# Moving the last gate projection (gd1) from the first attention half into the second, with its own accumulation buffer and later gate spills

A Trainium2 kernel in raw Bass, reviewed for correctness before it was run.

## The reference

~~~python
import math
import jax, jax.numpy as jnp
from jax import lax
import numpy as np
D_MODEL = 1024
BATCH = 1
SEQ = 128
DEPTH = 1
DEC_BATCH = 1
DEC_SEQ = 512
PAST_LEN = 256
GRID_W = 64
RET_HEADS = 4
RET_KD = D_MODEL // 8
RET_VD = D_MODEL // 4
RET_CHUNK = 128
DIFF_HEADS = 8
DIFF_HD = D_MODEL // 16
Q_BLOCK = 128
ROPE_BASE = 10000.0
N_GROUPS = 4
EXPERTS_PER_GROUP = 8
N_EXPERTS = N_GROUPS * EXPERTS_PER_GROUP
EXPERT_TOP_K = 2
EXPERT_FF = D_MODEL // 4
NORM_EPS = 1e-6
RET_QK_W = RET_HEADS * RET_KD
RET_V_W = RET_HEADS * RET_VD
DIFF_QK_W = DIFF_HEADS * 2 * DIFF_HD
DIFF_V_W = DIFF_HEADS * 2 * DIFF_HD
IN_WIDTHS = (RET_QK_W, RET_QK_W, RET_V_W, RET_V_W, DIFF_QK_W, DIFF_QK_W, DIFF_V_W, D_MODEL, D_MODEL)
IN_SPLITS = tuple(sum(IN_WIDTHS[:i + 1]) for i in range(len(IN_WIDTHS) - 1))
IN_W = sum(IN_WIDTHS)
kernel_name = 'hybrid_retention_diffattn_hmoe_diffusion_step'
F32 = jnp.float32
def rmsnorm(x, g):
    xf = x.astype(F32)
    y = xf * lax.rsqrt(jnp.mean(xf * xf, axis=-1, keepdims=True) + NORM_EPS)
    return (y * g.astype(F32)).astype(x.dtype)
def head_groupnorm(o, g):
    B, T = o.shape[0], o.shape[1]
    mu = jnp.mean(o, axis=-1, keepdims=True)
    d = o - mu
    y = d * lax.rsqrt(jnp.mean(d * d, axis=-1, keepdims=True) + NORM_EPS)
    return y.reshape(B, T, -1) * g.astype(F32)
def axial_rope(x):
    T, dh = x.shape[1], x.shape[-1]
    n_rows = T // GRID_W
    row = jnp.repeat(jnp.arange(n_rows), GRID_W).astype(F32)
    col = jnp.tile(jnp.arange(GRID_W), n_rows).astype(F32)
    axis_dim = dh // 2
    n_freq = axis_dim // 2
    inv = ROPE_BASE ** (-jnp.arange(n_freq, dtype=F32) / n_freq)
    def rot(part, pos):
        ang = pos[:, None] * inv[None, :]
        cos = jnp.cos(ang)[None, :, None, None, :]
        sin = jnp.sin(ang)[None, :, None, None, :]
        p1, p2 = part[..., :n_freq], part[..., n_freq:]
        return jnp.concatenate([p1 * cos - p2 * sin, p1 * sin + p2 * cos], axis=-1)
    xf = x.astype(F32)
    out = jnp.concatenate([rot(xf[..., :axis_dim], row), rot(xf[..., axis_dim:], col)], axis=-1)
    return out.astype(x.dtype)
def retention_chunkwise(q, k, v, log_gamma, s0):
    B, T, H, _ = q.shape
    dv = v.shape[-1]
    n = T // RET_CHUNK
    lg = log_gamma.astype(F32)
    pos = jnp.arange(RET_CHUNK, dtype=F32)
    rel = pos[:, None] - pos[None, :]
    intra = jnp.where(rel >= 0, jnp.exp(lg[:, None, None] * jnp.maximum(rel, 0.0)), 0.0)
    q_dec = jnp.exp(lg[:, None] * (pos + 1.0))[None]
    k_dec = jnp.exp(lg[:, None] * (RET_CHUNK - 1.0 - pos))[None]
    c_dec = jnp.exp(lg * RET_CHUNK)[None, :, None, None]
    def to_chunks(a):
        return a.astype(F32).reshape(B, n, RET_CHUNK, H, a.shape[-1]).swapaxes(0, 1)
    def step(s, qkv):
        qc, kc, vc = qkv
        scores = jnp.einsum('bihd,bjhd->bhij', qc, kc) * intra
        o = (jnp.einsum('bhij,bjhe->bihe', scores, vc)
             + jnp.einsum('bihd,bhi,bhde->bihe', qc, jnp.broadcast_to(q_dec, (B, H, RET_CHUNK)), s))
        s = c_dec * s + jnp.einsum('bjhd,bhj,bjhe->bhde', kc, jnp.broadcast_to(k_dec, (B, H, RET_CHUNK)), vc)
        return s, o
    s_final, o = lax.scan(step, s0.astype(F32), (to_chunks(q), to_chunks(k), to_chunks(v)))
    return o.swapaxes(0, 1).reshape(B, T, H, dv), s_final
def diff_attention(q, k, v, lam):
    B, Tq, H, _, dh = q.shape
    nb = Tq // Q_BLOCK
    qb = q.reshape(B, nb, Q_BLOCK, H, 2, dh).swapaxes(0, 1)
    vf = v.astype(F32)
    scale = dh ** -0.5
    def block(qblk):
        s = jnp.einsum('bqhcd,bkhcd->bchqk', qblk, k).astype(F32) * scale
        p = jax.nn.softmax(s, axis=-1)
        a = p[:, 0] - lam * p[:, 1]
        return jnp.einsum('bhqk,bkhe->bqhe', a, vf)
    o = lax.map(block, qb)
    return o.swapaxes(0, 1).reshape(B, Tq, H, v.shape[-1])
def mixer(h, ctx, lam, lam_init, w_in, lg_f, lg_b, ret_norm_g, subln_g, w_ret_o, w_diff_o, w_o):
    B, T, _ = h.shape
    rq, rk, rv, rg, dq, dk, dv, gr, gd = jnp.split(h @ w_in, IN_SPLITS, axis=-1)
    rq = rq.reshape(B, T, RET_HEADS, RET_KD)
    rk = rk.reshape(B, T, RET_HEADS, RET_KD) * (RET_KD ** -0.5)
    rv = rv.reshape(B, T, RET_HEADS, RET_VD)
    dq = dq.reshape(B, T, DIFF_HEADS, 2, DIFF_HD)
    dk = dk.reshape(B, T, DIFF_HEADS, 2, DIFF_HD)
    dv = dv.reshape(B, T, DIFF_HEADS, 2 * DIFF_HD)
    if ctx is None:
        s0_f = jnp.zeros((B, RET_HEADS, RET_KD, RET_VD), F32)
        s0_b = s0_f
        q_att, k_att, v_att = dq, dk, dv
    else:
        ctx_k, ctx_v, s0_f, s0_b = ctx
        q_att = axial_rope(dq)
        k_att = jnp.concatenate([axial_rope(dk), ctx_k.astype(dk.dtype)], axis=1)
        v_att = jnp.concatenate([dv, ctx_v.astype(dv.dtype)], axis=1)
    o_f, s_f = retention_chunkwise(rq, rk, rv, lg_f, s0_f)
    o_b, s_b = retention_chunkwise(rq[:, ::-1], rk[:, ::-1], rv[:, ::-1], lg_b, s0_b)
    o_r = head_groupnorm(o_f + o_b[:, ::-1], ret_norm_g)
    ret_out = (jax.nn.silu(rg.astype(F32)) * o_r).astype(h.dtype) @ w_ret_o
    o_d = diff_attention(q_att, k_att, v_att, lam)
    o_d = (o_d * lax.rsqrt(jnp.mean(o_d * o_d, axis=-1, keepdims=True) + NORM_EPS)
           * subln_g.astype(F32) * (1.0 - lam_init))
    diff_out = o_d.reshape(B, T, DIFF_V_W).astype(h.dtype) @ w_diff_o
    merged = jax.nn.sigmoid(gr) * ret_out + jax.nn.sigmoid(gd) * diff_out
    return merged @ w_o, dk, dv, s_f, s_b
def hier_moe(h, rgw, rgb, rew, reb, wg, wu, wd):
    B, T, D = h.shape
    hf = h.reshape(B * T, D)
    p_grp = jax.nn.softmax((hf @ rgw + rgb).astype(F32), axis=-1)
    p_top, g_idx = lax.top_k(p_grp, 1)
    e_logits = (hf @ rew + reb).astype(F32).reshape(-1, N_GROUPS, EXPERTS_PER_GROUP)
    e_logits = jnp.take_along_axis(e_logits, g_idx[:, :, None], axis=1)[:, 0]
    e_top, e_idx = lax.top_k(jax.nn.softmax(e_logits, axis=-1), EXPERT_TOP_K)
    w = p_top * e_top / jnp.sum(e_top, axis=-1, keepdims=True)
    gidx = g_idx * EXPERTS_PER_GROUP + e_idx
    combine = jnp.einsum('nk,nke->ne', w, jax.nn.one_hot(gidx, N_EXPERTS, dtype=F32))
    a = jax.nn.silu(jnp.einsum('nd,edf->nef', hf, wg)) * jnp.einsum('nd,edf->nef', hf, wu)
    y = jnp.einsum('nef,efd->nd', a * combine[:, :, None].astype(a.dtype), wd)
    return y.reshape(B, T, D)
def trunk_layer(x, mod, ctx, lam, lam_init, n1, n2, w_in, lg_f, lg_b, ret_norm_g, subln_g,
                w_ret_o, w_diff_o, w_o, rgw, rgb, rew, reb, wg, wu, wd):
    sh1, sc1, g1, sh2, sc2, g2 = jnp.split(mod, 6, axis=-1)
    h = rmsnorm(x, n1) * (1.0 + sc1) + sh1
    mix, k_c, v_c, s_f, s_b = mixer(h, ctx, lam, lam_init, w_in, lg_f, lg_b, ret_norm_g, subln_g,
                                    w_ret_o, w_diff_o, w_o)
    x = x + g1 * mix
    h2 = rmsnorm(x, n2) * (1.0 + sc2) + sh2
    x = x + g2 * hier_moe(h2, rgw, rgb, rew, reb, wg, wu, wd)
    return x, k_c, v_c, s_f, s_b
def setup_inputs(seed: int = 0) -> dict:
    key = jax.random.key(seed)
    ks = jax.random.split(key, 32)
    def nrm(k, shape, s):
        return jax.random.normal(k, shape, F32) * s
    base_logit = jnp.log(2.0 ** (5.0 + jnp.arange(RET_HEADS, dtype=F32)) - 1.0)
    return {
        'x_prompt': nrm(ks[0], (BATCH, SEQ, D_MODEL), 1.0),
        'x_sample': nrm(ks[1], (DEC_BATCH, DEC_SEQ, D_MODEL), 1.0),
        'cache_diff_k': nrm(ks[2], (DEC_BATCH, DEPTH, PAST_LEN, DIFF_HEADS, 2, DIFF_HD), 1.0),
        'cache_diff_v': nrm(ks[3], (DEC_BATCH, DEPTH, PAST_LEN, DIFF_HEADS, 2 * DIFF_HD), 1.0),
        'state_ret_fwd': nrm(ks[4], (DEC_BATCH, DEPTH, RET_HEADS, RET_KD, RET_VD), 0.5),
        'state_ret_bwd': nrm(ks[5], (DEC_BATCH, DEPTH, RET_HEADS, RET_KD, RET_VD), 0.5),
        'c': nrm(ks[6], (DEC_BATCH, D_MODEL), 1.0),
        'c_ctx': nrm(ks[7], (D_MODEL,), 1.0),
        'w_ada': nrm(ks[8], (DEPTH, D_MODEL, 6 * D_MODEL), 0.5 * D_MODEL ** -0.5),
        'b_ada': nrm(ks[9], (DEPTH, 6 * D_MODEL), 0.01),
        'norm1_g': 1.0 + nrm(ks[10], (DEPTH, D_MODEL), 0.01),
        'norm2_g': 1.0 + nrm(ks[11], (DEPTH, D_MODEL), 0.01),
        'w_in': nrm(ks[12], (DEPTH, D_MODEL, IN_W), D_MODEL ** -0.5),
        'ret_decay_fwd': base_logit[None] + nrm(ks[13], (DEPTH, RET_HEADS), 0.1),
        'ret_decay_bwd': base_logit[None] + nrm(ks[14], (DEPTH, RET_HEADS), 0.1),
        'ret_norm_g': 1.0 + nrm(ks[15], (DEPTH, RET_V_W), 0.01),
        'diff_lambda_q1': nrm(ks[16], (DEPTH, DIFF_HD), 0.1),
        'diff_lambda_k1': nrm(ks[17], (DEPTH, DIFF_HD), 0.1),
        'diff_lambda_q2': nrm(ks[18], (DEPTH, DIFF_HD), 0.1),
        'diff_lambda_k2': nrm(ks[19], (DEPTH, DIFF_HD), 0.1),
        'diff_subln_g': 1.0 + nrm(ks[20], (DEPTH, 2 * DIFF_HD), 0.01),
        'w_ret_o': nrm(ks[21], (DEPTH, RET_V_W, D_MODEL), RET_V_W ** -0.5),
        'w_diff_o': nrm(ks[22], (DEPTH, DIFF_V_W, D_MODEL), DIFF_V_W ** -0.5),
        'w_o': nrm(ks[23], (DEPTH, D_MODEL, D_MODEL), D_MODEL ** -0.5),
        'router_group_w': nrm(ks[24], (DEPTH, D_MODEL, N_GROUPS), D_MODEL ** -0.5),
        'router_group_b': nrm(ks[25], (DEPTH, N_GROUPS), 0.01),
        'router_expert_w': nrm(ks[26], (DEPTH, D_MODEL, N_EXPERTS), D_MODEL ** -0.5),
        'router_expert_b': nrm(ks[27], (DEPTH, N_EXPERTS), 0.01),
        'moe_w_gate': nrm(ks[28], (DEPTH, N_EXPERTS, D_MODEL, EXPERT_FF), D_MODEL ** -0.5),
        'moe_w_up': nrm(ks[29], (DEPTH, N_EXPERTS, D_MODEL, EXPERT_FF), D_MODEL ** -0.5),
        'moe_w_down': nrm(ks[30], (DEPTH, N_EXPERTS, EXPERT_FF, D_MODEL), EXPERT_FF ** -0.5),
        'final_norm_g': 1.0 + nrm(ks[31], (D_MODEL,), 0.01),
    }
def reference(x_prompt, x_sample, cache_diff_k, cache_diff_v, state_ret_fwd, state_ret_bwd, c, c_ctx,
              w_ada, b_ada, norm1_g, norm2_g, w_in, ret_decay_fwd, ret_decay_bwd, ret_norm_g,
              diff_lambda_q1, diff_lambda_k1, diff_lambda_q2, diff_lambda_k2, diff_subln_g,
              w_ret_o, w_diff_o, w_o, router_group_w, router_group_b, router_expert_w, router_expert_b,
              moe_w_gate, moe_w_up, moe_w_down, final_norm_g):
    xp, xs = x_prompt, x_sample
    silu_ctx = jax.nn.silu(c_ctx)
    silu_c = jax.nn.silu(c)
    ks_l, vs_l, sf_l, sb_l = [], [], [], []
    for l in range(DEPTH):
        lam_init = 0.8 - 0.6 * math.exp(-0.3 * l)
        lam = (jnp.exp(jnp.sum(diff_lambda_q1[l].astype(F32) * diff_lambda_k1[l].astype(F32)))
               - jnp.exp(jnp.sum(diff_lambda_q2[l].astype(F32) * diff_lambda_k2[l].astype(F32))) + lam_init)
        lg_f = jax.nn.log_sigmoid(ret_decay_fwd[l].astype(F32))
        lg_b = jax.nn.log_sigmoid(ret_decay_bwd[l].astype(F32))
        shared = (lam, lam_init, norm1_g[l], norm2_g[l], w_in[l], lg_f, lg_b, ret_norm_g[l], diff_subln_g[l],
                  w_ret_o[l], w_diff_o[l], w_o[l], router_group_w[l], router_group_b[l],
                  router_expert_w[l], router_expert_b[l], moe_w_gate[l], moe_w_up[l], moe_w_down[l])
        mod_p = silu_ctx @ w_ada[l] + b_ada[l]
        mod_s = (silu_c @ w_ada[l] + b_ada[l])[:, None, :]
        xp, k_c, v_c, s_f, s_b = trunk_layer(xp, mod_p, None, *shared)
        ks_l.append(k_c)
        vs_l.append(v_c)
        sf_l.append(s_f.astype(xp.dtype))
        sb_l.append(s_b.astype(xp.dtype))
        ctx = (cache_diff_k[:, l], cache_diff_v[:, l], state_ret_fwd[:, l], state_ret_bwd[:, l])
        xs, _, _, _, _ = trunk_layer(xs, mod_s, ctx, *shared)
    y_prompt = rmsnorm(xp, final_norm_g)
    y_sample = rmsnorm(xs, final_norm_g)
    new_diff_k = jnp.stack(ks_l, axis=1)
    new_diff_v = jnp.stack(vs_l, axis=1)
    new_ret_fwd = jnp.stack(sf_l, axis=1)
    new_ret_bwd = jnp.stack(sb_l, axis=1)
    return (y_prompt, y_sample, new_diff_k, new_diff_v, new_ret_fwd, new_ret_bwd)
_drawn_inputs = setup_inputs
def setup_inputs(seed=0):
    import zlib
    import numpy as np
    out = dict(_drawn_inputs(seed))
    spreads = {}
    factors = {'state_ret_fwd': 3.983,
     'state_ret_bwd': 4.076,
     'norm1_g': 4.864,
     'norm2_g': 6.699,
     'ret_norm_g': 8.0,
     'diff_lambda_q1': 3.787,
     'diff_lambda_q2': 4.562,
     'diff_lambda_k2': 3.753,
     'diff_subln_g': 8.0,
     'router_group_b': 8.0,
     'router_expert_b': 8.0,
     'final_norm_g': 5.79}
    for name, (base, spread) in spreads.items():
        noise = np.random.default_rng([zlib.crc32(name.encode()), seed]).standard_normal(out[name].shape)
        drawn = base * np.exp(spread * noise) if base else spread * noise
        out[name] = __import__('jax').numpy.asarray(drawn.astype(out[name].dtype))
    for name, factor in factors.items():
        out[name] = (out[name] * factor).astype(out[name].dtype)
    return out
~~~

## The kernel before

This version passed the check below.

Parts that the change does not touch are left out, as marked.

~~~python
from contextlib import ExitStack
import numpy as np
import concourse.bass as bass
from concourse import mybir
F32 = mybir.dt.float32
F32R = mybir.dt.float32r
BF16 = mybir.dt.bfloat16
I32 = mybir.dt.int32
U32 = mybir.dt.uint32
ALU = mybir.AluOpType
ACT = mybir.ActivationFunctionType
AXX = mybir.AxisListType.X
P = 128
D = 1024
KC = D // P
HK = KC // 2
NT = 5
PT = NT - 1
N512 = 512
N256 = 256
RH, RK, RV = 4, 128, 256
AH, DH = 8, 64
CTX = 256
KEYS = 512 + CTX
GRP, EPG, NE, FF = 4, 8, 32, 256
BLK = 64
PAIRS = NE // 2
OVER = 20
SLOTS = (NE + OVER) * BLK
NPAIR = (NE + OVER) // 2
NOWHERE = 4096
EPS = 1e-6
BIG = 1e30
def host_constants():
# ... lines 35 to 67 left out
    tile, choice = np.tile(np.arange(NT), 2)[None, :], np.repeat(np.arange(2), NT)[None, :]
# ... lines 69 to 79 left out
def build(nc, a, o, coff, roff, nconst, nroute):
    ctx = ExitStack()
    with ctx:
        sem_names = {}
        def sem(name):
            s = ctx.enter_context(nc.semaphore(name))
            sem_names[name] = s
            return s
        def sb(name, shape, dt=F32):
            return ctx.enter_context(nc.sbuf_tensor(name, shape, dt))
        KB = 256
# ... lines 91 to 95 left out
        def split_at(name, kb, k, n, dt=F32R):
            return nc.alloc_sbuf_tensor_at(name, [P, k, n], dt, offset=arena_base + int(kb * 1024))
        def tiles(kb, t, n):
            return at(kb, t * n).rearrange("p (t n) -> p t n", t=t)
        setup_n = coff["ident"][0]
        const, const0 = sb("const", [P, nconst - setup_n]), at(20, setup_n)
        def C(k):
            lo, hi = coff[k]
            return const0[:, lo:hi] if lo < setup_n else const[:, lo - setup_n:hi - setup_n]
        dq, dk, dv = tiles(0, NT, N512), tiles(10, NT, N512), tiles(20, NT, N512)
        rq, rk = tiles(30, NT, N512), tiles(40, NT, N512)
        ctx_k, ctx_v = tiles(30, 2, N512), tiles(34, 2, N512)
        gate_t, gate_p = tiles(38, 2, N512), tiles(42, 2, N512)
        rope_t = tiles(82, 4, 256)
        w_raw = [split_at(f"w_loaded{i}", kb, HK, N512, F32)[:] for i, kb in enumerate((86, 102, 138))]
        w_lo = [split_at(f"w_low{i}", kb, HK, N512) for i, kb in enumerate((86, 102, 138))]
        w_hi = [split_at(f"w_high{i}", kb, HK, N512) for i, kb in enumerate((94, 110, 146))]
        w_buf = lambda i: i if i < 3 else (i - 3) % 2
        w_turn = lambda i: 1 if i < 3 else (i - 3) // 2 + 2
        left = {}
        for kind, whole_kb, high_kb in (("h", 158, 118), ("o", 138, 118), ("od", 118, 178), ("m", 178, 138)):
            left[kind] = (split_at(kind + "_whole", whole_kb, NT, D, F32), split_at(kind + "_high", high_kb, NT, D),
                          split_at(kind + "_low", whole_kb, NT, D))
        rv, gd_t = tiles(138, NT, D), tiles(138, NT, D)
        xn = tiles(0, NT, D)
        merge = tiles(158, NT, D)
        od = tiles(178, NT, D)
        gate_sum = od[:, :, N512:D]
        states_b = tiles(178, 4, D)
        ret = tiles(178, NT, D)
        state_f, state_out = at(50, D), tiles(54, 2, D)
        rqT, rkT = at(62, N512), at(64, N512)
        qf, qb = at(66, N512), at(68, N512)
        sm, ks = at(70, N512), tiles(72, 2, N512)
        square_t = at(76, D)
        qT = [at(50 + 2.5 * i, N512 + P) for i in range(2)]
        kT = [at(58 + 3.5 * i, KEYS + P) for i in range(2)]
        probs = at(67, 2 * KEYS).rearrange("p (c n) -> p c n", c=2)
        mixed = at(73, KEYS)
        mixedT = [at(76 + 3 * i, KEYS) for i in range(2)]
        ada_chunk = [at(kb, KC * N512).rearrange("p (k v n) -> p k v n", k=KC, v=2) for kb in (138, 178, 30)]
        chunk_buf = (0, 1, 2, 1)
        ada_place = [at(kb, 4 * N512) for kb in (178, 186)]
        ada_turn = lambda i: (i - KC) // 2 + 1
        ada_sum = [[at(0, 4 * N512), at(8, 4 * N512)], [at(20, 4 * N512), at(198, 4 * N512)]]
        pick = at(69, 2 * 32)
        on_vector = lambda i: i < KC + 12
        bias_rows, mod_rows = tiles(50, 3, N512), tiles(56, 3, N512)
        rows = at(62, P)
        rows_t = at(62.5, P)
# ... lines 146 to 160 left out
        R = lambda k: route[:, roff[k][0]:roff[k][1]]
# ... lines 162 to 241 left out
        bn_s, bn_a = sb("bn_s", [P, RH, 6]), sb("bn_a", [P, RH, 2])
        var_e, ret_rstd = sb("var_e", [P, RH]), sb("ret_rstd", [P, RH])
        neg_mx = sb("neg_mx", [P, 2, 2])
        den, rden, coef = sb("den", [P, 2, 2]), sb("rden", [P, 2, 2]), sb("coef", [P, 2])
        od_ss, od_rstd = sb("od_ss", [P, NT, AH]), sb("od_rstd", [P, NT, AH])
        ps = ctx.enter_context(nc.psum_tensor("ps", [P, 8, N512], F32))
        B = lambda i: ps[:, i, :]
        psf = ps[:].rearrange("p b n -> p (b n)")
        score = [psf[:, (2 + 2 * c) * N512:(2 + 2 * c) * N512 + KEYS] for c in range(2)]
        pv_out, pv_square = B(7)[:, CTX:CTX + P], B(7)[:, CTX + P:CTX + 2 * P]
        logit_out = lambda t: B(2 if t == PT else 7)[:, t * 36:(t + 1) * 36]
        h2_dram = nc.dram_tensor("h2_rows", [NT * P, D], F32).ap()
        gates_dram = nc.dram_tensor("gates", [2, P, NT, D], F32).ap()
        y_dram = nc.dram_tensor("y_rows", [2 * NT * P, D], F32).ap()
        mod_dram = nc.dram_tensor("mod_rows_dram", [2, 6 * D], F32).ap()
        w_in = a["w_in"][0]
        off = dict(rq=0, rk=512, rv0=1024, rv1=1536, rg0=2048, rg1=2560, dq0=3072, dq1=3584, dk0=4096,
                   dk1=4608, dv0=5120, dv1=5632, gr0=6144, gr1=6656, gd0=7168, gd1=7680)
        SECTIONS = ["rq", "rk", "rv0", "rv1", "dq0", "dk0", "dv0", "rg0", "rg1", "gr0", "gr1", "gd0", "gd1", "dq1", "dk1", "dv1",
                    "wr0", "wr1", "wd0", "wd1", "wo0", "wo1"]
        UNITS = [(s, kh) for s in SECTIONS for kh in range(2)]
        unit_at = {u: i for i, u in enumerate(UNITS)}
        LEFT = lambda s: {"wr": "o", "wd": "od", "wo": "m"}.get(s[:2], "h")
        def section_source(s, kh):
            if s in off:
                m, c = w_in, off[s]
            else:
                m = {"wr": a["w_ret_o"], "wd": a["w_diff_o"], "wo": a["w_o"]}[s[:2]][0]
                c = 512 * int(s[2])
            return m[N512 * kh:N512 * (kh + 1), c:c + N512].rearrange("(k p) n -> p k n", p=P)
        FIRST_BANK = (0, 1, 3, 4, 5)
        STAY = {s: FIRST_BANK for s in ("rk", "rv0", "rv1")}
        STAY.update({s: (2, 3, 4, 5, 6) for s in ("rg0", "rg1", "dq1", "dk1", "dv1", "wd0", "wd1", "wo0")})
        STAY["wo1"] = (0, 1, 2, 0, 1)
        plan = []
        dense = []
        def put_dense(*item):
            plan.append(("dense", len(dense)))
            dense.append(item)
        def emit(item):
            if item[0] in ("cv", "split", "gate", "rope"):
                plan.append(item)
            else:
# ... lines 285 to 297 left out
        def ropes(s):
            return [("rope", s, t) for t in range(PT)]
        def gate_section(s):
            second = unit(s, 1)
            for t in range(NT):
# ... lines 303 to 333 left out
        UPDATES = [("b", 3), ("b", 2), ("b", 1), ("f", PT), ("b", PT), ("f", 0), ("f", 1), ("f", 2)]
# ... lines 335 to 364 left out
        steps = [(h, t) for h in range(AH) for t in range(NT)]
        def attention(half, work):
            for i in range(3):
                prep(4 * half, i)
            mine = [s for s in range(len(steps)) if steps[s][0] // 4 == half]
            extra = {4 * half + h: [(4 * half + h + 1, i) for i in range(3)] for h in range(3)}
            products = sum(item[0] == "mm" for item in work)
            share, k = [[] for _ in mine], 0
            for item in work:
                k += item[0] == "mm"
                share[max(k - 1, 0) * len(mine) // products].append(item)
            for j, s in enumerate(mine):
                h, t = steps[s]
                plan.append(("S", s))
                if j:
                    plan.append(("AT", s - 1))
                plan.append(("E", s))
                for item in share[j]:
                    emit(item)
                if t in (1, 2, 3) and h in extra:
                    prep(*extra[h][t - 1])
                if j:
                    plan.append(("PV", s - 1))
                    if t == 0:
                        plan.append(("H", h - 1))
            plan.append(("AT", mine[-1]))
            plan.append(("PV", mine[-1]))
            plan.append(("H", 4 * half + 3))
        attention(0, [x for s in ("gr0", "gr1", "gd0", "gd1") for x in gate_section(s)])
        for item in section("dq1") + section("dk1", ropes("dq1")) + section("dv1", ropes("dk1")):
            emit(item)
        for t in range(2):
            emit(("split", "o", t, 0))
        first = []
        for item in section("wr0"):
            first.append(item)
            if item[0] == "mm":
                t = item[2]
                if item[3] == 0:
                    if t + 2 < NT:
                        first.append(("split", "o", t + 2, 0))
                    if t >= 2:
                        first.append(("split", "o", t - 2, 1))
                elif t + 3 < NT:
                    first.append(("split", "o", t + 3, 1))
        attention(1, first + section("wr1"))
        plan.append(("att_end",))
        for n, item in enumerate(with_left("od", "wd0") + section("wd1")):
            emit(item)
            if item[0] == "mm" and item[1:] in (("wd1", 1, 0), ("wd1", 2, 0), ("wd1", 3, 0), ("wd1", 4, 0)):
                plan.append(("W", item[2] - 1))
            if item == ("mm", "wd1", 3, 1):
                plan.append(("LB",))
        for item in with_left("m", "wo0"):
            emit(item)
            if item == ("mm", "wo0", 1, 1):
                plan.append(("B",))
        last = [("mm", "wo1", 0, 0), ("cv", len(UNITS) - 1), ("mm", "wo1", 1, 0), ("R", 0, 0), ("mm", "wo1", 2, 0), ("L", 0, 0),
                ("mm", "wo1", 0, 1), ("mm", "wo1", 1, 1), ("R", 0, 1), ("R", 1, 0), ("mm", "wo1", 3, 0),
                ("L", 0, 1), ("L", 1, 0), ("Q", 0),
# ... lines 425 to 497 left out
        RET = [PT, 0, 1, 2, 3]
# ... lines 499 to 553 left out
        def wait_freed(eng, n):
            e, v = freed[n]
            eng.wait_ge(freed_a if e == "A" else freed_d, v)
        def free(ins, n):
            ins.then_inc(freed_a if freed[n][0] == "A" else freed_d, 1)
        @block.sync
        def _(sp):
# ... lines 561 to 639 left out
            def gate_out(s, t):
                v = spill_at[(s, t)]
                c0 = N512 * int(s[2])
                sp.wait_ge(tanh_done, len(gate_at) + v + 1)
                sp.dma_start(gates_dram[0 if s[:2] == "gr" else 1, :, t, c0:c0 + N512], gate_t[:, v % 2, :]).then_inc(st_gate[v % 2], 16)
            def load_gate(v):
                _, s, t, kh = dense[wr_items[v]]
                c0 = N512 * int(s[2])
                if v >= 2:
                    sp.wait_ge(merged, v - 1)
                sp.dma_start(gate_t[:, v % 2, :], gates_dram[0, :, t, c0:c0 + N512]).then_inc(ld_gr[v % 2], 16)
            def load_ctx(half):
                c0 = N512 * half
# ... lines 653 to 665 left out
            def load_router():
                sp.wait_ge(rope_done, len(rope_at))
                sp.dma_start(rw[:, :, 0:GRP], a["router_group_w"][0].rearrange("(k p) n -> p k n", p=P)).then_inc(ld_route, 16)
                sp.dma_start(rw[:, :, GRP:36], a["router_expert_w"][0].rearrange("(k p) n -> p k n", p=P)).then_inc(ld_route, 16)
# ... lines 670 to 679 left out
            for e in plan:
                if e[0] == "first":
                    load_w(3)
                    load_w(4)
                elif e[0] == "ada":
                    if e[1] + 2 < 3 * KC:
                        load_ada(e[1] + 2)
                elif e == ("sum", 2):
                    mod_out()
                elif e[0] == "U" and e[1] in (3, 4) and e[2] == 1:
                    state_out_dma(e[1] - 3)
                elif e[0] == "ret_end":
                    sp.wait_ge(pe_rt, NT)
                    sp.wait_ge(u_keys, len(UPDATES))
                    load_ctx(0)
                elif e[0] == "N" and e[1] < 2:
                    t = e[1]
                    sp.wait_ge(h2_ready, t + 1)
                    sp.dma_start(h2_dram[t * P:(t + 1) * P, :], h2[t]).then_inc(st_h2[row_part[t]], 16)
                elif e[0] == "gate":
                    gate_out(*e[1:])
                elif e == ("PV", 19):
                    sp.wait_ge(pe_pv, 20)
                    load_ctx(1)
                elif e[0] == "att_end":
                    residual()
                    sp.dma_start(route, a["route"]).then_inc(ld_route, 16)
                    sp.dma_start(n2_row, a["norm2_g"][0].partition_broadcast(P)).then_inc(ld_route, 16)
                elif e[0] == "dense":
                    n = e[1]
                    item = dense[n]
                    if n in unit_end:
                        i = unit_end[n]
                        if 4 < i + 2 < len(UNITS) and i + 2 not in act_loads:
                            load_w(i + 2)
                        if 6 <= i < 6 + 2 * NT:
                            sp.wait_ge(pool_set, 2)
                            sp.dma_start(y_dram[(i - 6) * P:(i - 5) * P, :], h2[0]).then_inc(st_fin, 16)
                        if UNITS[i] == ("wr0", 0):
                            load_router()
                        elif UNITS[i] == ("wd0", 0):
                            load_expert(0, 0)
                        elif UNITS[i] == ("wd0", 1):
                            load_expert(1, 1)
                        elif UNITS[i] == ("wo0", 0):
                            load_expert(5, 5)
                        if item[1][:2] == "dk" and item[3] == 1:
                            keys_out(int(item[1][2]))
                        elif item[1][:2] == "dv" and item[3] == 1:
                            values_out(int(item[1][2]))
                    if n in wr_items and wr_items.index(n) + 2 < len(wr_items):
                        load_gate(wr_items.index(n) + 2)
                    if n == last_of["dv1"]:
                        for x in st_gate:
                            sp.wait_ge(x, 16 * len(spill_at) // 2)
                        for v in range(2):
                            load_gate(v)
                    elif n == last_of["wr1"]:
                        sp.wait_ge(pe_dense, n + 1)
                        sp.dma_start(gd_t, gates_dram[1]).then_inc(ld_gd, 16)
                    elif n == last_of["wo1"]:
                        sp.wait_ge(pe_dense, n + 1)
                        load_gate_up(2, 2)
                    elif item == ("mm", "wo1", PT, 0):
                        sp.wait_ge(pe_dense, n + 1)
                        load_down(2, 2)
                    elif item == ("T4", "m", PT, 1):
                        sp.wait_ge(pe_dense, n + 1)
                        for i in range(2):
                            sp.dma_start(scale2[:, i, :], mod_dram[i, 4 * D:5 * D].partition_broadcast(P)).then_inc(ld_row2, 16)
                            sp.dma_start(shift2[:, i, :], mod_dram[i, 3 * D:4 * D].partition_broadcast(P)).then_inc(ld_row2, 16)
            sp.wait_ge(h2_ready, PT)
            load_gate_up(3, 3)
            sp.wait_ge(pe_logits, NT)
            sp.wait_ge(st_h2[1], 16)
            load_down(4, 4)
# ... lines 756 to 804 left out
            for t in range(NT):
                sp.wait_ge(fin_ready, t + 1)
                dst = o["out_p"][0] if t == PT else o["out_s"][0][t * P:(t + 1) * P, :]
                sp.dma_start(dst, y1[:, t, :]).then_inc(st_fin, 16)
            sp.wait_ge(st_fin, 16 * 3 * NT)
            sp.wait_ge(st_ret, 16 * 2)
            sp.wait_ge(st_kv[0], 16 * 2)
            sp.wait_ge(st_kv[1], 16 * 2)
        @block.tensor
        def _(pe):
# ... lines 815 to 900 left out
            def dense_item(n):
# ... lines 902 to 906 left out
                elif item[:2] == ("mm", "rg0") and begins:
                    pe.wait_ge(rt_read, NT)
                    pe.wait_ge(sc_masked, NT)
                    pe.wait_ge(u_read, 2 * len(UPDATES))
                    if item[2] >= 3:
                        pe.wait_ge(o_read, NT)
# ... lines 913 to 996 left out
            for e in plan:
# ... lines 998 to 1005 left out
                elif e[0] == "LB":
                    pe.wait_ge(w_prep, 4)
                    pe.wait_ge(mixed_ready, len(steps))
                    pe.wait_ge(pv_read, len(steps))
                    pe.matmul(B(7)[:, 256:256 + 72], R("ones"), shift_sum.rearrange("p s n -> p (s n)"), start=True, stop=True).then_inc(pe_lb, 1)
                elif e[0] == "ada" and not on_vector(e[1]):
# ... lines 1012 to 1060 left out
                elif e[0] == "S":
# ... lines 1062 to 1065 left out
                    if s == len(steps) // 2:
                        wait_freed(pe, where[("mm", "dv1", PT)])
                    if s:
                        pe.wait_ge(exp_done, 2 * s)
                    else:
                        wait_freed(pe, where[("mm", "rg1", PT)])
                        pe.wait_ge(sc_masked, NT)
                        pe.wait_ge(rt_read, NT)
                        pe.wait_ge(u_read, 2 * len(UPDATES))
                        pe.wait_ge(o_read, NT)
                    spans = [(0, 0, N512), (1, 0, N512), (0, N512, KEYS), (1, N512, KEYS)] if t < PT else [(0, 0, P), (1, 0, P)]
# ... lines 1077 to 1082 left out
                elif e[0] == "AT":
# ... lines 1084 to 1090 left out
                    else:
                        pe.wait_ge(o_read, NT)
                        pe.wait_ge(u_read, 2 * len(UPDATES))
                    for k in range(6 if t < PT else 1):
                        if s and k == 4:
# ... lines 1096 to 1162 left out
            def pair_gathered(p, par, turn):
                pe.wait_ge(ld_xg[par], 16 * turn + 16)
                pe.wait_ge(xt_read, p)
                gathered(par).then_inc(pe_xt, 1)
            def pair(p, par, slot, turn, wturn, first=False, last=False):
                for i in range(2):
                    pe.wait_ge(ld_gu[slot + i], 32 * wturn + 32)
# ... lines 1170 to 1249 left out
        def _(act):
            act.wait_ge(ld_rows, 16 * 7)
            act.activation(rows_t[0:16, :], rows[0:16, :], ACT.Tanh, scale=0.5).then_inc(act_set, 1)
            for t in range(NT):
                act.wait_ge(ld_x[t], 16)
# ... lines 1255 to 1257 left out
            def decay_logs():
                act.wait_ge(dve_set, 3)
                act.activation(dec_e[:], dec_n[:], ACT.Exp, scale=-1.0).then_inc(act_set, 1)
                act.wait_ge(dve_set, 4)
                act.activation(dec_e[:], dec_n[:], ACT.Ln).then_inc(act_set, 1)
# ... lines 1263 to 1271 left out
            def high_weights(i):
                act.wait_ge(ld_w[w_buf(i)], 16 * w_turn(i))
                act.copy(w_hi[w_buf(i)][:], w_raw[w_buf(i)]).then_inc(w_rounded, 1)
            def rows_of_chunk(c):
                act.wait_ge(pe_chunk, c + 1)
                if c >= 2:
                    act.wait_ge(pe_select, c - 1)
                act.copy(mod_rows[:, c % 2, :], B(6 + c % 2)).then_inc(chunk_rows, 1)
            def high_chunk(c):
                whole, high, _ = left["h"]
# ... lines 1282 to 1290 left out
            def first_units():
                for t in range(NT):
# ... lines 1293 to 1295 left out
                    act.wait_ge(pe_xnT, 2 * t + 1)
                    act.copy(left["h"][0][:, t, 0:N512], B(FIRST_BANK[2 * t % 4])).then_inc(xnT_a, 1)
                high_chunk(0)
                rows_of_chunk(1)
# ... lines 1300 to 1308 left out
                for t in range(NT):
                    act.wait_ge(pe_first, t + 2)
                    act.copy(rq[:, t, :], B(FIRST_BANK[t])).then_inc(rq_out, 1)
            def scale_copy(dst, src, s, b=None):
                if b is None:
                    return act.activation(dst, src, ACT.Copy, scale=s)
                return act.activation(dst, src, ACT.Identity, scale=s, bias=b)
            def dense_item(n):
                item = dense[n]
                src = B(bank[n])
                if item[0] == "T4":
# ... lines 1320 to 1334 left out
                    else:
# ... lines 1336 to 1339 left out
                        elif what == "od":
                            if t == 0:
                                wait_freed(act, where[("mm", "wr1", PT)])
                            ins = scale_copy(left["od"][0][:, t, N512 * half:N512 * (half + 1)], src, cols[:, 24:25])
                        else:
                            ins = scale_copy(left["m"][0][:, t, N512 * half:N512 * (half + 1)], src, 0.5)
                    free(ins, n)
                    return
                _, s, t, kh = item
                kind = s[:2]
                if kind == "rg" and kh == 1:
                    act.wait_ge(pe_dense, n + 1)
                    u = gate_at[item[1:]] - 1
                    if u == 0:
                        act.wait_ge(pe_rt, NT)
                        act.wait_ge(u_keys, len(UPDATES))
                    if u >= 2:
                        act.wait_ge(gate_done, u - 1)
                    act.activation(gate_t[:, u % 2, :], src, ACT.Tanh, scale=0.5).then_inc(tanh_done, 1)
                    return
                if freed[n][0] != "A":
                    return
                act.wait_ge(pe_dense, n + 1)
                if kind in ("gr", "gd"):
                    if (s, t) in spill_at and spill_at[(s, t)] >= NT:
                        act.wait_ge(tanh_done, len(gate_at) + spill_at[(s, t)] - NT + 1)
                    free(act.copy(gate_sum[:, t, :], src), n)
                    return
                if kind == "dv" or kind == "dk":
                    if s[2] == "1" and t == PT:
                        act.wait_ge(st_kv[0], 16 * 2)
                if s == "dq0" and t == 0:
                    act.wait_ge(dve_set, 6)
                    act.wait_ge(ada_rows, 2)
                dst = {"rk": rk, "rv": rv, "dq": dq, "dk": dk, "dv": dv, "wr": merge}[kind]
                c0 = N512 * int(s[2]) if kind in ("rv", "wr") else 0
                free(act.copy(dst[:, t, c0:c0 + N512], src), n)
            def gate_part(s, t):
                v = spill_at[(s, t)]
                if v == 0:
                    act.wait_ge(gate_done, len(gate_at))
                if v >= 2:
                    act.wait_ge(st_gate[v % 2], 16 * (v // 2))
                wait_freed(act, index[("mm", s, t, 1)])
                act.activation(gate_t[:, v % 2, :], gate_sum[:, t, :], ACT.Tanh, scale=0.5).then_inc(tanh_done, 1)
            def high_part(what, t, half):
                wait_freed(act, where[("T4", what, t, half)])
                c = slice(N512 * half, N512 * (half + 1))
                act.copy(left[what][1][:, t, c], left[what][0][:, t, c]).then_inc(x_rounded, 1)
            for e in plan:
                if e[0] == "first":
                    first_units()
                elif e[0] == "dense":
                    dense_item(e[1])
                    i = unit_end.get(e[1], -2) + 2
                    if i in act_loads:
                        act.wait_ge(pe_dense, e[1] + 1)
                        act.dma_start(w_raw[w_buf(i)], section_source(*UNITS[i])).then_inc(ld_w[w_buf(i)], 16)
                elif e[0] == "split":
                    high_part(*e[1:])
                elif e[0] == "gate":
                    gate_part(*e[1:])
                elif e[0] == "Q":
# ... lines 1403 to 1416 left out
                elif e[0] == "RT":
# ... lines 1418 to 1426 left out
                    act.copy(rqT, B(2))
                    act.copy(rkT, B(3)).then_inc(rt_read, 1)
                elif e[0] == "O":
                    i = RET.index(e[1])
                    act.wait_ge(pe_o, i + 1)
                    act.copy(ret[:, e[1], 0:N512], B(5))
                    act.copy(ret[:, e[1], N512:D], B(6)).then_inc(o_read, 1)
                elif e[0] == "E":
                    s = e[1]
# ... lines 1436 to 1439 left out
                    for c in range(2):
                        act.wait_ge(max_ready, 2 * s + c + 1)
                        act.activation(probs[:, c, 0:n], score[c][:, 0:n], ACT.Exp, bias=neg_mx[:, s % 2, c:c + 1],
                                       scale=-1.0, accum_out=den[:, s % 2, c:c + 1]).then_inc(exp_done, 1)
                elif e[0] == "AT":
                    s = e[1]
                    act.wait_ge(pe_at, s + 1)
                    if steps[s][1] < PT:
                        act.copy(mixedT[s % 2][:, 0:N512], B(6))
                        act.copy(mixedT[s % 2][:, N512:KEYS], B(7)[:, 0:CTX]).then_inc(at_read, 1)
                    else:
                        act.copy(mixedT[s % 2][:, 0:P], B(6)[:, 0:P]).then_inc(at_read, 1)
                elif e[0] == "PV":
                    s = e[1]
# ... lines 1454 to 1468 left out
            act.wait_ge(roots, NT)
            act.activation(h2[PT], x1[:, PT, :], ACT.Copy, scale=rstd[:, PT:NT]).then_inc(prompt_scaled, 1)
            act.copy(before_b, R("before"))
            act.copy(ones_b, R("ones")).then_inc(route_a, 1)
            row_store(3)
            row_store(4)
            act.wait_ge(route_d, 1)
            act.activation(g_diff, g_diff, ACT.Exp).then_inc(route_a, 1)
            act.wait_ge(route_d, 2)
            act.activation(hot_row[:, :, 1, :], hot_x, ACT.Copy, scale=R("place")).then_inc(route_a, 1)
            act.wait_ge(route_d, 3)
            act.activation(e_x, e_x, ACT.Exp).then_inc(route_a, 1)
# ... lines 1481 to 1485 left out
            def pair_gate(p, par):
                act.wait_ge(pe_gu, p + 1)
                act.activation(act_t[:, par, :], B(2 + par)[:, 0:FF], ACT.Tanh, scale=0.5).then_inc(gu_tanh, 1)
            def pair_hidden(p, par):
                act.wait_ge(pe_aT, p + 1)
                act.copy(act_aT[par], B(4)[:, 0:2 * P].rearrange("p (k n) -> p k n", k=2)).then_inc(aT_read, 1)
            def whole(p, par):
                pair_gate(p, par)
# ... lines 1494 to 1508 left out
            for n in range(2):
                c = slice(n * N512, (n + 1) * N512)
                act.copy(y_high[:, 0, c], y_out[:, 1, c]).then_inc(y_rounded, 1)
            n_over = act.value_load(n_ov[0:1, 0:1], min_val=0, max_val=OVER)
            with act.If(n_over > 0):
                with act.Fori(0, OVER // 2) as j:
                    with act.If(n_over > 2 * j):
# ... lines 1516 to 1519 left out
                        act.wait_ge(ov_gu, j + 1)
                        act.activation(act_t[:, 0, :], B(2)[:, 0:FF], ACT.Tanh, scale=0.5).then_inc(ov_tanh, 1)
                        act.wait_ge(ov_aT, j + 1)
                        act.copy(act_aT[0], B(4)[:, 0:2 * P].rearrange("p (k n) -> p k n", k=2)).then_inc(ov_ar, 1)
                    with act.Else():
                        act.nop()
            with act.Else():
                act.nop()
            def scaled_out(t):
                act.wait_ge(roots, NT + t + 1)
                act.wait_ge(fin_scaled, t + 1)
                act.activation(y1[:, t, :], y1[:, t, :], ACT.Copy, scale=rstd[:, t:t + 1]).then_inc(fin_ready, 1)
            for t in range(NT):
                act.wait_ge(x2_ready, t + 1)
# ... lines 1534 to 1538 left out
        def _(dve):
# ... lines 1540 to 1651 left out
            def dense_item(n):
                item = dense[n]
                src = B(bank[n])
                if item[0] == "T4":
# ... lines 1656 to 1664 left out
                    else:
                        if what == "od" and t == 0:
                            wait_freed(dve, where[("mm", "wr1", PT)])
                        ins = dve.tensor_scalar(left[what][0][:, t, N512 * half:N512 * (half + 1)], src,
                                                cols[:, 24:25] if what == "od" else 0.5, None, ALU.mult)
# ... lines 1670 to 1676 left out
                c = slice(c0, c0 + N512)
                if kind == "rg":
                    u = gate_at[item[1:]]
                    dve.wait_ge(tanh_done, u)
                    if u == 1:
                        dve.wait_ge(o_normed, NT)
                    free(dve.scalar_tensor_tensor(out=gate_p[:, u % 2, :], in0=gate_t[:, (u - 1) % 2, :], scalar=1.0,
                                                  in1=src, op0=ALU.add, op1=ALU.mult), n)
                    wait_freed(dve, n)
                    dve.tensor_tensor(ret[:, t, c], ret[:, t, c], gate_p[:, u % 2, :], ALU.mult).then_inc(gate_done, 1)
                    return
                dve.wait_ge(pe_dense, n + 1)
                if kind in ("dq", "dk", "dv"):
                    dst = {"dq": dq, "dk": dk, "dv": dv}[kind]
                    wait_freed(dve, index[("mm", s, t, 0)])
                    free(dve.tensor_tensor(dst[:, t, :], dst[:, t, :], src, ALU.add), n)
                elif kind in ("gr", "gd"):
                    wait_freed(dve, index[("mm", s, t, 0)])
                    free(dve.tensor_tensor(gate_sum[:, t, :], gate_sum[:, t, :], src, ALU.add), n)
                elif kind == "wr":
                    v = wr_items.index(n)
                    wait_freed(dve, index[("mm", s, t, 0)])
                    free(dve.tensor_tensor(merge[:, t, c], merge[:, t, c], src, ALU.add), n)
                    wait_freed(dve, n)
                    dve.wait_ge(ld_gr[v % 2], 16 * (v // 2 + 1))
                    n_merged[0] += 1
                    dve.scalar_tensor_tensor(out=merge[:, t, c], in0=gate_t[:, v % 2, :], scalar=1.0, in1=merge[:, t, c],
                                             op0=ALU.add, op1=ALU.mult).then_inc(merged, 1)
                elif kind == "wd":
                    dve.wait_ge(ld_gd, 16)
                    dve.wait_ge(merged, n_merged[0])
                    n_merged[0] += 1
                    free(dve.scalar_tensor_tensor(out=merge_t, in0=gd_t[:, t, c], scalar=1.0, in1=src, op0=ALU.add, op1=ALU.mult), n)
                    wait_freed(dve, n)
                    dve.tensor_tensor(merge[:, t, c], merge[:, t, c], merge_t, ALU.add).then_inc(merged, 1)
                elif kind == "wo":
                    dve.wait_ge(ld_x1, 16 * (NT + 2))
# ... lines 1714 to 1717 left out
                    n_out[0] += 1
                    free(dve.tensor_tensor(merge_t, src, g1_rows[:, 1 if t == PT else 0, c], ALU.mult), n)
                    wait_freed(dve, n)
                    dve.tensor_tensor(x1[:, t, c], x1[:, t, c], merge_t, ALU.add).then_inc(x1_ready, 1)
# ... lines 1722 to 1740 left out
            def router_input(t):
                if t == 0:
                    dve.wait_ge(st_fin, 16 * 2 * NT)
                    dve.wait_ge(ld_route, 16 * 6)
                    dve.wait_ge(ld_row2, 16 * 4)
# ... lines 1746 to 1990 left out
            def gated_rows(par):
                return dve.tensor_tensor(y_out[:, par, :], psf[:, 5 * N512:7 * N512], g2_of, ALU.mult)
            def pair_rows(p, par, turn, first=False):
                if not (first and par == 0):
                    dve.wait_ge(y_d, p)
# ... lines 1996 to 2000 left out
            def pair_act(p, par):
                dve.wait_ge(gu_tanh, p + 1)
                silu_up(B(2 + par), par, (gu_half, p + 1), gu_act, p)
            def pair(p, par, turn, first=False):
                pair_act(p, par)
                if first and par == 0:
# ... lines 2007 to 2053 left out
        def _(pool):
# ... lines 2055 to 2067 left out
            def keys(u):
                dirn, t = UPDATES[u]
                if u == 0:
                    pool.wait_ge(dve_set, 6)
                    pool.wait_ge(mod_cols, 2)
                    pool.wait_ge(st_mod, 16 * 8)
                wait_freed(pool, where[("mm", "rv1", PT)])
                if u >= 2:
                    pool.wait_ge(pe_u, 2 * (u - 1))
# ... lines 2077 to 2134 left out
            pool.wait_ge(idx_ready, 2)
            pool.wait_ge(st_fin, 16 * 2 * NT)
            for p in range(PAIRS):
                if p + 2 < PAIRS:
# ... lines 2139 to 2166 left out
_INS = ["x_prompt", "x_sample", "cache_diff_k", "cache_diff_v", "state_ret_fwd", "state_ret_bwd", "c", "c_ctx", "w_ada",
# ... lines 2168 to 2171 left out
_OUTS = [("out_p", (1, 128, D)), ("out_s", (1, 512, D)), ("out_k", (1, 1, 128, AH, 2, DH)), ("out_v", (1, 1, 128, AH, 2 * DH)),
         ("out_ret_f", (1, 1, RH, RK, RV)), ("out_ret_b", (1, 1, RH, RK, RV))]
def kernel(**inputs):
# ... lines 2175 to 2180 left out
    a = {k[3:]: nc.dram_tensor(k, v.shape, F32, kind="ExternalInput").ap() for k, v in arrays.items()}
    o = {n: nc.dram_tensor(n, shape, F32, kind="ExternalOutput").ap() for n, shape in _OUTS}
# ... lines 2183 to 2186 left out
~~~

## The change

The four gate projections all filled the tensor engine during the first attention half, while the second half had less dense work to hide behind its softmax. This version moves section `gd1` after `dv1` in the weight stream and feeds it into `attention(1, ...)` ahead of `wr0`. The second half's heads need the upper half of `od`, so `gd1` sums into a new area, `late_sum`, at 198 KB. The reload of the spilled `gr` gates moves from the end of `dv1` to the last `gd1` spill.

~~~diff
--- before.py
+++ after.py
@@ -120,8 +120,10 @@
         xn = tiles(0, NT, D)
         merge = tiles(158, NT, D)
         od = tiles(178, NT, D)
         gate_sum = od[:, :, N512:D]
+        late_sum = tiles(198, NT, N512)
+        sum_of = lambda s: late_sum if s == "gd1" else gate_sum
         states_b = tiles(178, 4, D)
         ret = tiles(178, NT, D)
         state_f, state_out = at(50, D), tiles(54, 2, D)
         rqT, rkT = at(62, N512), at(64, N512)
@@ -256,9 +258,9 @@
         mod_dram = nc.dram_tensor("mod_rows_dram", [2, 6 * D], F32).ap()
         w_in = a["w_in"][0]
         off = dict(rq=0, rk=512, rv0=1024, rv1=1536, rg0=2048, rg1=2560, dq0=3072, dq1=3584, dk0=4096,
                    dk1=4608, dv0=5120, dv1=5632, gr0=6144, gr1=6656, gd0=7168, gd1=7680)
-        SECTIONS = ["rq", "rk", "rv0", "rv1", "dq0", "dk0", "dv0", "rg0", "rg1", "gr0", "gr1", "gd0", "gd1", "dq1", "dk1", "dv1",
+        SECTIONS = ["rq", "rk", "rv0", "rv1", "dq0", "dk0", "dv0", "rg0", "rg1", "gr0", "gr1", "gd0", "dq1", "dk1", "dv1", "gd1",
                     "wr0", "wr1", "wd0", "wd1", "wo0", "wo1"]
         UNITS = [(s, kh) for s in SECTIONS for kh in range(2)]
         unit_at = {u: i for i, u in enumerate(UNITS)}
         LEFT = lambda s: {"wr": "o", "wd": "od", "wo": "m"}.get(s[:2], "h")
@@ -389,14 +391,12 @@
                         plan.append(("H", h - 1))
             plan.append(("AT", mine[-1]))
             plan.append(("PV", mine[-1]))
             plan.append(("H", 4 * half + 3))
-        attention(0, [x for s in ("gr0", "gr1", "gd0", "gd1") for x in gate_section(s)])
+        attention(0, [x for s in ("gr0", "gr1", "gd0") for x in gate_section(s)])
         for item in section("dq1") + section("dk1", ropes("dq1")) + section("dv1", ropes("dk1")):
             emit(item)
-        for t in range(2):
-            emit(("split", "o", t, 0))
-        first = []
+        first = [("split", "o", t, 0) for t in range(2)] + gate_section("gd1")
         for item in section("wr0"):
             first.append(item)
             if item[0] == "mm":
                 t = item[2]
@@ -697,8 +697,13 @@
                     sp.wait_ge(h2_ready, t + 1)
                     sp.dma_start(h2_dram[t * P:(t + 1) * P, :], h2[t]).then_inc(st_h2[row_part[t]], 16)
                 elif e[0] == "gate":
                     gate_out(*e[1:])
+                    if e[1:] == ("gd1", PT):
+                        for x in st_gate:
+                            sp.wait_ge(x, 16 * len(spill_at) // 2)
+                        for v in range(2):
+                            load_gate(v)
                 elif e == ("PV", 19):
                     sp.wait_ge(pe_pv, 20)
                     load_ctx(1)
                 elif e[0] == "att_end":
@@ -728,14 +733,9 @@
                         elif item[1][:2] == "dv" and item[3] == 1:
                             values_out(int(item[1][2]))
                     if n in wr_items and wr_items.index(n) + 2 < len(wr_items):
                         load_gate(wr_items.index(n) + 2)
-                    if n == last_of["dv1"]:
-                        for x in st_gate:
-                            sp.wait_ge(x, 16 * len(spill_at) // 2)
-                        for v in range(2):
-                            load_gate(v)
-                    elif n == last_of["wr1"]:
+                    if n == last_of["wr1"]:
                         sp.wait_ge(pe_dense, n + 1)
                         sp.dma_start(gd_t, gates_dram[1]).then_inc(ld_gd, 16)
                     elif n == last_of["wo1"]:
                         sp.wait_ge(pe_dense, n + 1)
@@ -1362,9 +1362,11 @@
                 act.wait_ge(pe_dense, n + 1)
                 if kind in ("gr", "gd"):
                     if (s, t) in spill_at and spill_at[(s, t)] >= NT:
                         act.wait_ge(tanh_done, len(gate_at) + spill_at[(s, t)] - NT + 1)
-                    free(act.copy(gate_sum[:, t, :], src), n)
+                    if s == "gd1" and t == 0:
+                        act.wait_ge(st_fin, 16 * 2 * NT)
+                    free(act.copy(sum_of(s)[:, t, :], src), n)
                     return
                 if kind == "dv" or kind == "dk":
                     if s[2] == "1" and t == PT:
                         act.wait_ge(st_kv[0], 16 * 2)
@@ -1380,9 +1382,9 @@
                     act.wait_ge(gate_done, len(gate_at))
                 if v >= 2:
                     act.wait_ge(st_gate[v % 2], 16 * (v // 2))
                 wait_freed(act, index[("mm", s, t, 1)])
-                act.activation(gate_t[:, v % 2, :], gate_sum[:, t, :], ACT.Tanh, scale=0.5).then_inc(tanh_done, 1)
+                act.activation(gate_t[:, v % 2, :], sum_of(s)[:, t, :], ACT.Tanh, scale=0.5).then_inc(tanh_done, 1)
             def high_part(what, t, half):
                 wait_freed(act, where[("T4", what, t, half)])
                 c = slice(N512 * half, N512 * (half + 1))
                 act.copy(left[what][1][:, t, c], left[what][0][:, t, c]).then_inc(x_rounded, 1)
@@ -1691,9 +1693,9 @@
                     wait_freed(dve, index[("mm", s, t, 0)])
                     free(dve.tensor_tensor(dst[:, t, :], dst[:, t, :], src, ALU.add), n)
                 elif kind in ("gr", "gd"):
                     wait_freed(dve, index[("mm", s, t, 0)])
-                    free(dve.tensor_tensor(gate_sum[:, t, :], gate_sum[:, t, :], src, ALU.add), n)
+                    free(dve.tensor_tensor(sum_of(s)[:, t, :], sum_of(s)[:, t, :], src, ALU.add), n)
                 elif kind == "wr":
                     v = wr_items.index(n)
                     wait_freed(dve, index[("mm", s, t, 0)])
                     free(dve.tensor_tensor(merge[:, t, c], merge[:, t, c], src, ALU.add), n)
~~~

## The check

The check is the build for the chip, then a run in the instruction-level simulator with its race detector on. The run must end, and the outputs must be finite and agree with the reference within bounds. The ways it can end:

A. it passes
B. a data race: two accesses to the same memory (SBUF, PSUM or DRAM) that nothing orders, a PSUM bank conflict among them
C. a semaphore race: a wait that different increments can meet, or an increment or clear that is not ordered with a wait and can change what the wait sees
D. deadlock or hang: instructions wait on each other for ever, whether the build finds the cycle, the simulator stops, or the run times out
E. NaN or inf turns up in an output or on the way
F. wrong values: finite, but they differ from the reference by more than the check allows
G. a read of memory that was never written or still holds another tile's data, or an access out of bounds
H. the build refuses the kernel: no space, an operand or instruction that the hardware rules do not allow, or a check of the builder such as low-precision accumulation
I. the chip stops the program with an error

## The review, before the run

**Sum buffer.** `gate_sum` is `od[:, :, N512:D]`, which heads 4 to 7 appear to fill in the second half, so a separate buffer is needed. `late_sum` covers 198 to 208 KB, and `od` ends at 198. All three users (ACT copy, DVE add, ACT Tanh) go through `sum_of(s)`. The new `act.wait_ge(st_fin, 16 * 2 * NT)` matches ten zeroing DMAs from units 6 to 15, all issued long before `gd1`. `ada_sum` at 198 is early setup. The arena's end and the `h2` addresses are not shown, so a little doubt remains there.

**Gate spills.** There are 20 spills, ten per parity, so `16 * len(spill_at) // 2` = 160 on each `st_gate`. SP waits for both after the `("gd1", PT)` spill and only then refills `gate_t`. `load_gate(2)` comes later, at the first `wr0` second-half item. `gd_t` is loaded after `wr1`, hence after all spills. No semaphore problem or wait cycle is visible.

**Weights.** `SECTIONS` and the emission order agree: `dq1, dk1, dv1, gd1, wr0`. The two-buffer rotation goes by unit index and stays consistent.

**PSUM.** `gd1` is not in `STAY`, so it should take the same dense banks as `wr0` and `wr1` in this half.

**Left operands: the place that deserves least trust.** The table reads `("h", 158, 118), ("o", 138, 118)`. The high part of `h` and the high part of `o` therefore share 118 to 138 KB with the same `[P, NT, D]` layout. `LEFT("gd1")` is `"h"`, so every `gd1` matmul needs the high part of `h` there.

Before the change, the first `("split", "o", t, 0)` items followed `dv1`, the last user of `h`. Now the list is `first = [("split", "o", t, 0) for t in range(2)] + gate_section("gd1")`. Both splits precede a section that still reads `h`.

On ACT, a split runs `act.copy(left[what][1][:, t, c], left[what][0][:, t, c])`. For t = 0 and 1 it overwrites columns 0:512 of the high area. Those bytes are the operand of `("mm", "gd1", 0, 0)` and `("mm", "gd1", 1, 0)`.

Does anything order them? `high_part` waits only for the evacuation of `("T4", "o", t, half)`, which is old. The second half has 30 products over 20 steps, so `share[0]` holds both splits and the first two `gd1` products.

- PE order is `S 20`, mm gd1 0 0, mm gd1 1 0, `S 21`.
- ACT order is `E 20`, split 0, split 1, then the `gd1` evacuations.
- `E 20` waits for `max_ready`, which follows the scores and not the `gd1` products. ACT's `pe_dense` wait for `gd1` comes after the splits.
- PE's next wait on ACT's softmax is `exp_done` at `S 21`, after the two products. It covers `E 20`, not the splits.
- Weight conversion appears to run one unit ahead, as in `("mm", "wo1", 0, 0), ("cv", len(UNITS) - 1)`. The conversion for `("gd1", 0)` would then precede the splits on ACT and would not order them before the matmul.

So ACT's write and PE's read of the same SBUF bytes are unordered either way. The matmul may well run first in time, since ACT is busy with two Exp instructions, but a happens-before detector still reports it. If a hidden wait did put the splits first, the first 256 sample tokens would on a chip use `o`'s high part in half of the `gd` gate, which is finite and wrong.

Later splits are safe. `("split", "o", 2, 0)` follows the first `wr0` product, and by then ACT has evacuated `gd1`'s kh = 0 products through `pe_dense` waits. The half-1 splits come later still.

**Numerics.** Otherwise unchanged: the same products, sums and Tanh.

A 4%, B 81%, C 1%, D 2%, E 1%, F 7%, G 1%, H 3%, I 0%

Forecast: B

## The result

The version failed with a data race.

~~~text
RaceCondition: Single-core race (core 0)
WRITE(o_high_62) without proper synchronization with prior op READ(h_high_59) which is PE instruction #2451, but this WRITE is only synchronized with PE instructions through #2449.
Prior Instruction I-3523 :  PE Matmult out=[dt.float32@ps_set+512:[[4096, 128], [1, 512]]] in=[dt.float32r@w_low1_53_set:[[2048, 128], [1, 512]], dt.float32r@h_high_59_set:[[5120, 128], [1, 128]]] start_tensor_calc=False stop_tensor_calc=False tile_size=(128, 128) tile_position=(0, 0) 
Current Instruction I-6783 : ACT TensorCopy wait:S[freed_a]>=31 out=[dt.float32r@o_high_62_set:[[5120, 128], [1, 512]]] in=[dt.float32@o_whole_61_set:[[5120, 128], [1, 512]]]  update:S[x_rounded]++1
~~~

## The repair

A later version passed the same check. Against the failing version:

~~~diff
--- before.py
+++ after.py
@@ -389,19 +389,21 @@
                     plan.append(("PV", s - 1))
                     if t == 0:
                         plan.append(("H", h - 1))
             plan.append(("AT", mine[-1]))
             plan.append(("PV", mine[-1]))
             plan.append(("H", 4 * half + 3))
         attention(0, [x for s in ("gr0", "gr1", "gd0") for x in gate_section(s)])
         for item in section("dq1") + section("dk1", ropes("dq1")) + section("dv1", ropes("dk1")):
             emit(item)
-        first = [("split", "o", t, 0) for t in range(2)] + gate_section("gd1")
+        first = gate_section("gd1")
+        for t in range(2):
+            first.insert(first.index(("mm", "gd1", t + 1, 1)) + 1, ("split", "o", t, 0))
         for item in section("wr0"):
             first.append(item)
             if item[0] == "mm":
                 t = item[2]
                 if item[3] == 0:
                     if t + 2 < NT:
                         first.append(("split", "o", t + 2, 0))
                     if t >= 2:
                         first.append(("split", "o", t - 2, 1))
~~~

## Why

**Shared bytes.** The table `("h", 158, 118), ("o", 138, 118)` puts the high part of `h` and the high part of `o` on the same 20 KB at 118 KB. Both have layout `[P, NT, D]`. `LEFT("gd1")` is `"h"`, so after the change `gd1` reads this area during the second attention half. The splits for `wr0` write `o` into it in the same half.

**The faulty line.**

`first = [("split", "o", t, 0) for t in range(2)] + gate_section("gd1")`

It emits two overwrites of the area ahead of a section that still reads it. Before the change the splits followed `dv1`, which was then the last section to use `h`.

**Order of events.** The second half has 30 products (ten each for `gd1`, `wr0`, `wr1`) over 20 steps. An item goes to `share[max(k - 1, 0) * len(mine) // products]`. The splits (k = 0) and the first two products (k = 1 and 2) all get index 0.

- ACT runs `E 20`, both splits, then the `gd1` evacuations.
- PE runs `S 20`, then the two products.
- `high_part` waits only on `where[("T4", what, t, half)]`, the evacuation of the `o` transpose. This fits the message's `wait:S[freed_a]>=31`.
- ACT's `act.wait_ge(pe_dense, n + 1)` for the `gd1` products comes after the splits.
- `E 20` waits on `max_ready`, which depends on the scores and not on the products.

Nothing therefore orders the write after the read.

**Matching the message.**

- `o_high_62_set:[[5120, 128], [1, 512]]` has no offset. The row is 5 × 1024, so this is tile 0, columns 0 to 511: `("split", "o", 0, 0)`.
- The read `h_high_59_set:[[5120, 128], [1, 128]]` also has no offset, so it is tile 0, columns 0 to 127.
- `("gd1", 0)` is unit 30, and `(30 - 3) % 2` is 1, which fits `w_low1`.
- The output at `ps_set+512` is bank 1. That excludes `dv1`, whose `STAY` banks are 2 to 6.

The earlier gate sections also read `h` with weight buffer 1, but ACT has already waited for and evacuated their first-half products. The reader is therefore a matmul of `("mm", "gd1", 0, 0)`. The write is ordered after PE only through #2449, and the read is #2451.

**The repair.** `first = gate_section("gd1")` removes the early splits. `first.insert(first.index(("mm", "gd1", t + 1, 1)) + 1, ("split", "o", t, 0))` puts them after second-half products of `gd1`. By then ACT has passed its `pe_dense` waits for the first-half products. Those evacuations must be on ACT, because DVE only adds the second half to them. A half-0 split overwrites columns 0 to 511, which within `gd1` only the first-half products read.

The repair adds no wait. It uses waits that ACT already executes, so it cures the race and does not merely silence the check. The order of the splits among themselves is unchanged, and the two moved ones still precede the `wr0` products. All three added lines belong to the cure.

**Not settled.** The bodies of `unit`, `section` and most of `gate_section` are left out. That all first-half products precede the second-half ones, and that they alone read columns 0 to 511, is read from how the splits are keyed. What #2449 and #2450 are is not shown; #2449 could be the end of the scores of `S 20`. The detector stopped at this pair. The second split has the same shape against `("mm", "gd1", 1, 0)`, but no run reports it.

## On a chip

By the code, ACT and PE have no semaphore between this write and this read, and the Trainium skill's page "Trainium Architecture — The Big Picture" calls unsynchronised concurrent access to the same memory a real hazard. If the split won, `gd1` would multiply its first-half weights by `o`'s high part for that tile and give finite wrong gates with no error. In the simulated run the read is the prior operation, and how often the write would win on a chip is not shown.

## The review in hindsight

The forecast was right in letter and place. The deciding step was to read the `left` table as addresses and see that "The high part of `h` and the high part of `o` therefore share 118 to 138 KB". It then compared the new list with the old one and found the splits ahead of the section's reads.

It closed the case by listing what each engine had waited for at that moment: `high_part` on the old transpose only, `E 20` on the scores, and "ACT's `pe_dense` wait for `gd1` comes after the splits". The tool's message agrees with this: a `freed_a` wait, and order with PE only through #2449, two instructions before the matmul that reads.

It also foresaw that the read might come first in time and still be reported, which is what the message shows. It gave wrong values 7% and described what the opposite order would do on a chip. No real flaw shows.

## What to carry to other kernels

When a section of work moves later in a schedule, list every buffer it still reads and look for later tenants of the same addresses, under other names too. Then check that each overwrite comes after a wait, on the writing engine, that covers the moved reads. A wait for the overwrite's own source need not cover the old readers. Where the writing engine already waits for those readers, placing the overwrite after that wait can be the whole repair.
